# A change to a kernel

A Trainium2 kernel in raw Bass. Each change is traced through the code before it is run; then its result is given, and at the end why.

## The inputs

From the reference program:

~~~python
D_MODEL = 1024
BATCH = 1
SEQ = 256
DEPTH = 1
N_MEM = 256
D_MIX = D_MODEL
DN_HEADS = 4
DN_HEAD_DIM = 128
DN_WIDTH = DN_HEADS * DN_HEAD_DIM
CONV_WIDTH = 4
CHUNK = 64
S5_WIDTH = D_MIX - DN_WIDTH
S5_CH_PER_GROUP = 16
S5_GROUPS = S5_WIDTH // S5_CH_PER_GROUP
S5_STATE = 64
X_HEADS = 4
X_HEAD_DIM = D_MODEL // X_HEADS
D_FF = -(-8 * D_MODEL // (3 * 256)) * 256
EPS = 1e-6
OFF_Q = 0
OFF_K = OFF_Q + DN_WIDTH
OFF_V = OFF_K + DN_WIDTH
OFF_Z = OFF_V + DN_WIDTH
OFF_A = OFF_Z + DN_WIDTH
OFF_B = OFF_A + DN_HEADS
OFF_U = OFF_B + DN_HEADS
D_IN = OFF_U + S5_WIDTH
DEPTH_2 = 2
HEAD_DIM = 64
N_HEADS = D_MODEL // HEAD_DIM
N_SB_HEADS = N_HEADS // 2
N_MOBA_HEADS = N_HEADS - N_SB_HEADS
N_FOX_HEADS = N_HEADS
Q_BLOCK = 128
MOBA_BLOCK = 256
MOBA_TOPK = 3
ROPE_THETA = 10000.0
MEM_LEN = 256
XA_HEADS = 4
XA_HEAD_DIM = 64
XA_DIM = XA_HEADS * XA_HEAD_DIM
D_FF_2 = 2816
CONV_WIDTH_2 = 3
RMS_EPS = 1e-6
NEG_INF = -1e9
N_EVEN = (DEPTH_2 + 1) // 2
N_ODD = DEPTH_2 // 2
def setup_inputs(seed=0):
    out = dict(first_inputs(seed))
    for name, value in second_inputs(seed + 1).items():
        if name != "x":
            out[name + "_2"] = value
    return out
def setup_inputs(seed=0):
    import zlib
    import numpy as np
    out = dict(_drawn_inputs(seed))
    spreads = {}
    factors = {'norm_mix_g': 3.097,
     'dn_norm_g': 4.849,
     's5_a_re': 8.0,
     's5_a_im': 3.014,
     's5_b_re': 4.348,
     's5_b_im': 4.272,
     's5_c_re': 4.276,
     's5_c_im': 4.274,
     's5_log_dt': 3.15,
     's5_b_glu': 8.0,
     'norm_x_g': 8.0,
     'norm_mem_g': 8.0,
     'norm_ffn_g': 3.123,
     'norm_mix_g_2': 3.486,
     'norm_xa_g_2': 8.0,
     'norm_mem_g_2': 8.0,
     'norm_ffn_g_2': 2.951,
     'ffn_conv_b_2': 2.914,
     'final_norm_g_2': 2.791}
    for name, (base, spread) in spreads.items():
        noise = np.random.default_rng([zlib.crc32(name.encode()), seed]).standard_normal(out[name].shape)
        drawn = base * np.exp(spread * noise) if base else spread * noise
        out[name] = __import__('jax').numpy.asarray(drawn.astype(out[name].dtype))
    for name, factor in factors.items():
        out[name] = (out[name] * factor).astype(out[name].dtype)
    return out
~~~

## The kernel

This version passes the check below. Parts that the changes do not touch are left out, as marked.

~~~python
import itertools
from contextlib import ExitStack
import numpy as np
import concourse.bass as bass
from concourse import mybir
P = 128
T = 256
D = 1024
KD = D // P
TT = T // P
F32, F32R, BF16, I32 = mybir.dt.float32, mybir.dt.float32r, mybir.dt.bfloat16, mybir.dt.int32
ACT = mybir.ActivationFunctionType
# ... lines 13 to 15 left out
NF = 22
# ... lines 17 to 62 left out
SLOT = {x: s for s, x in enumerate(in_turn())}
ROW_OF = [ROW[name] + j for name, j in SLOT]
FIRST = {name: SLOT[name, 0] for name in ROW}
# ... lines 66 to 102 left out
NEXT_V = {"mx0": "ab_v", "mx1": "fox_v"}
# ... lines 104 to 147 left out
    half = 32
# ... lines 149 to 155 left out
class Signals:
    def __init__(self, nc, ctx, known):
        self.nc, self.ctx, self.known = nc, ctx, known
        self.sems, self.counts, self.events = {}, {}, {}
    def sem(self, label):
        if label not in self.sems:
            self.sems[label] = self.ctx.enter_context(self.nc.semaphore(label))
            self.counts[label] = 0
        return self.sems[label]
    def inc(self, label, *events, by=1):
        sem = self.sem(label)
        self.counts[label] += by
        for e in events:
            assert e not in self.events, e
            self.events[e] = (label, self.counts[label])
        return sem, by
    def at(self, event):
        if self.known is None:
            return self.sem("first_pass"), 1
        label, value = self.known[event]
        return self.sem(label), value
# ... lines 177 to 202 left out
def build(nc, io, known):
    with ExitStack() as ctx:
        sig = Signals(nc, ctx, known)
        inc, at, last = sig.inc, sig.at, sig.last
# ... lines 207 to 214 left out
        AH, AL = (A_PARTS[:, :, i, :] for i in range(2))
# ... lines 216 to 218 left out
        H = sb("h", [P, KD, T])
# ... lines 220 to 224 left out
        R, MR1, MR2 = (sb(n, [P, T])[:] for n in ("rstd", "mem_rstd1", "mem_rstd2"))
        RC = sb("rstd_cols", [P, 3, TT])
        SQ = sb("squares", [P, 2, T])
        SMALL = sb("small", [P, 512])
        ONES_D = sb("ones_d", [P, P])
# ... lines 230 to 232 left out
        PS = ctx.enter_context(nc.psum_tensor("banks", [P, 8, 512], F32))
        bank = [PS[:, i, :] for i in range(8)]
        def area(at_col, *shape):
            n = int(np.prod(shape))
            assert at_col + n <= ARENA_COLS, (at_col, n)
            v = ARENA[:, at_col:at_col + n]
            if len(shape) == 2:
                v = v.rearrange("p (a b) -> p a b", a=shape[0])
            if len(shape) == 3:
                v = v.rearrange("p (a b c) -> p a b c", a=shape[0], b=shape[1])
            return v
        def par(name, i=0, rows=slice(0, P), n=1):
            return PARS[rows, PAR[name] + i:PAR[name] + i + n]
        def con(name, w=None, at_=0, rows=slice(0, P)):
            c = CON[name] + at_
            return CONS[rows, c:c + w]
# ... lines 249 to 254 stand in the diff
        def sel(h, lo, n, w=P):
            return CONS[lo:lo + n, CON["ident"] + lo + h:CON["ident"] + lo + h + 1].to_broadcast([n, w])
# ... lines 257 to 262 left out
        A = (AH, AL)
# ... lines 264 to 306 left out
        GATE = sb("gates", [P, 2, T])
        SS = GATE[:, 0, :]
# ... lines 309 to 314 stand in the diff
        SBA = [area(7680 + 768 * i, 2, 384) for i in range(2)]
        SBM = [area(9216 + 768 * i, 2, 384) for i in range(2)]
# ... lines 317 to 334 left out
        def _(sp):
            sp.dma_start(PARS[:], io["pars"]).then_inc(*inc("pars_landed", "pars", by=16))
            sp.dma_start(H[:], io["x"]).then_inc(*inc("x_landed", "x", by=16))
            for s in range(SLOTS):
                if s == 2:
                    sp.dma_start(CONS[:], io["cons"]).then_inc(*inc("cons_landed", "cons", by=16))
                if s == 3:
                    sp.dma_start(BRE, io["b_re"]).then_inc(*inc("b_re_landed", "b_re", by=16))
                    sp.dma_start(BIM, io["b_im"]).then_inc(*inc("b_im_landed", "b_im", by=16))
                    sp.dma_start(CRE, io["c_re"]).then_inc(*inc("c_re_landed", "c_re", by=16))
                    sp.dma_start(CIM, io["c_im"]).then_inc(*inc("c_im_landed", "c_im", by=16))
                if s == 5:
                    sp.dma_start(MEM1, io["mem1"]).then_inc(*inc("mem1_landed", "mem1", by=16))
                    sp.dma_start(MEM2, io["mem2"]).then_inc(*inc("mem2_landed", "mem2", by=16))
                if s == FIRST["w_out"] + 6:
                    sp.wait_ge(*at(("o", 1)))
                    sp.dma_start(MEM2L, io["mem2"]).then_inc(*inc("mem2_again", "mem2l", by=16))
                if s == FIRST["ffn0"] + 8:
                    sp.wait_ge(*at(("h", "f0", 0)))
                    sp.dma_start(LATE, io["late"]).then_inc(*inc("late_landed", "late", by=16))
                    sp.dma_start(POSI, io["pos"].to_broadcast([P, T])).then_inc(*inc("pos_landed", "pos", by=16))
                if s >= RAW_SLOTS:
# ... lines 357 to 367 stand in the diff
            def acc_take(key):
                if ACC_BEFORE[key]:
# ... lines 370 to 412 left out
            def tok_slot(name, j, x, x_ready, sums=None, middle=None):
# ... lines 414 to 417 left out
                for b in range(8 * j // w, 8 * (j + 1) // w):
# ... lines 419 to 426 left out
                    for tt in range(TT):
                        out = acc((name, nh, tt))[:, 0:w * P]
                        cols = slice(tt * P, tt * P + P)
# ... lines 430 to 446 left out
            def rstd_cols(tag, src, b=bank[2]):
                pe.wait_ge(*at(("r", tag)))
                for tt in range(TT):
                    ins = tp(b[:, T + 32 * tt:T + 32 * tt + 32], src[0:32, tt * P:tt * P + P], ident[0:32, 0:32])
                ins.then_inc(*inc("sums_done", ("rc_ps", tag)))
# ... lines 452 to 551 left out
            def delta_y(l):
# ... lines 553 to 556 left out
                for n in range(8):
# ... lines 558 to 562 left out
                    elif l == 5:
                        for q in (0, 2):
                            ins = mm(b[BAND[q + 1], 32 * n:32 * n + 32], LT[BAND[q], n, 32 * q + 32:32 * q + 64],
                                     XC[BAND[q], n, :], start=True, stop=True, tile_position=(32 * q, 32 * q + 32),
                                     skip_group_check=True)
# ... lines 568 to 571 left out
            def delta_p(l):
# ... lines 573 to 585 left out
                for n in range(8):
                    if l == 5:
                        for q in (1, 3):
                            ins = mm(b[BAND[q - 1], 32 * n:32 * n + 32], Y5[BAND[q], n, :], XTC[BAND[q], n, :],
                                     start=True, stop=True, tile_position=(32 * q, 32 * q - 32),
                                     skip_group_check=True)
# ... lines 592 to 726 left out
            def x_turn(h):
# ... lines 728 to 732 left out
                ins.then_inc(*inc("turned_done", ("tp", "xa", h)))
# ... lines 734 to 753 left out
            late = lambda k: ("whole", "mem2l", k)
            fm("m_k1", 0, MEM2L, late, ahead_of={2: lambda: x_scores(3), 6: lambda: x_turn(2)})
# ... lines 756 to 769 stand in the diff
                        pe.wait_ge(*at(("row_scaled", tt, half)))
                        for m in range(4 * half, 4 * half + 4):
                            ins = tp(bank[4 * tt + m // 2][:, m % 2 * P:(m % 2 + 1) * P],
                                     VF[:, tt, m * P:(m + 1) * P], ident)
                            if m % 2:
                                ins.then_inc(*inc("turned_done", ("fin_turned", tt, m // 2)))
            def ffn(name, tag):
                s = FIRST[name]
                for f in range(NF + 1):
                    if f < NF:
                        for g in range(2):
                            out = acc_take((name, 2 * f + g))[:, 0:T]
                            slot_ready(s)
                            for k in range(KD):
# ... lines 784 to 791 left out
                                    ins = mm(out, w[1], BH[:, k, :], start=False, stop=k == KD - 1)
                                else:
# ... lines 794 to 821 stand in the diff
                        pe.wait_ge(*at((name, "rows_out", half, tt)))
                    for m in range(4 * half, 4 * half + 4):
                        for tt in range(TT):
                            ins = tp(bank[4 + m // 2][:, m % 2 * T + tt * P:m % 2 * T + (tt + 1) * P],
                                     VF[:, tt, m * P:(m + 1) * P], ident)
                        if m % 2:
                            ins.then_inc(*inc("turned_done", (name, "bank", m // 2)))
# ... lines 829 to 832 left out
            def pair_turn(tag, p):
# ... lines 834 to 837 left out
                ins.then_inc(*inc("turned_done", ("tp", tag, p)))
# ... lines 839 to 866 left out
            def sb_scores(p):
                pe.wait_ge(*at(("ab_q", "scaled", p)))
                pe.wait_ge(*at(("ab_k", "scaled", p)))
                if p == 0:
                    pe.wait_ge(*at(("rc", "mx0")))
                if p >= 2:
                    pe.wait_ge(*at(("sb_arg", p - 2)))
                for e, b in enumerate(pair_banks(p)):
                    mm(bank[b][:, 0:T], KF[HALF[e], p, 0:P], QF[HALF[e], p, :], start=True, stop=True,
                       skip_group_check=True)
                for e, b in enumerate(pair_banks(p)):
                    ins = mm(bank[b][:, T:T + P], KF[HALF[e], p, P:T], QF[HALF[e], p, P:T], start=False, stop=True,
                             skip_group_check=True)
                ins.then_inc(*inc("scores_done", ("s", "sb", p)))
            def sb_cum(p):
                pe.wait_ge(*at(("sb_sp", p)))
                for e, b in enumerate(pair_banks(p)):
                    M = SBM[p % 2][:, e, :]
                    mm(bank[b][:, 0:T], con("n_tri", P), M[:, 0:T], start=False, stop=True, skip_group_check=True)
                    mm(bank[b][:, P:T], con("n_ones", P), M[:, T:T + P], start=False, stop=True,
                       skip_group_check=True)
                    ins = mm(bank[b][:, T:T + P], con("n_tri", P), M[:, T:T + P], start=False, stop=True,
                             skip_group_check=True)
# ... lines 890 to 959 left out
            def memory_attention(l):
# ... lines 961 to 970 left out
                for h in range(4):
# ... lines 972 to 978 left out
                    ins.then_inc(*inc("turned_done", ("tp", tag, h)))
# ... lines 980 to 996 left out
            def fox_scores(p):
# ... lines 998 to 1005 left out
                for e, b in enumerate(pair_banks(p)):
                    pick = FOX_SEL[0:96, 2 * p + e:2 * p + e + 1]
                    for tt in range(TT):
                        out = bank[b][:, tt * P:tt * P + (tt + 1) * P]
                        mm(out, CB[0:96, 0, tt * P:(tt + 1) * P], pick.to_broadcast([96, (tt + 1) * P]),
                           start=False, stop=False, skip_group_check=True)
                        mm(out, pick.to_broadcast([96, P]), CB[0:96, 1, 0:(tt + 1) * P],
                           start=False, stop=False, skip_group_check=True)
                    ins = mask(b)
# ... lines 1015 to 1023 stand in the diff
                if u < 16:
# ... lines 1025 to 1032 stand in the diff
                    pair_turn("fox", FOX_TURN_AT[u])
                if u in FOX_VALUES_AT:
                    p = FOX_VALUES_AT[u]
                    pair_values("fox", p, ("pt", "fox", p), turned[p])
            residual("fox_o", B, lambda k: ("att_in", "fox", k), ahead_of={4: lambda: last_values("fox", "fox")})
            for m in range(2):
                fm("m_q1", m, A, lambda k: ("a_lo", "xa1", k), whole_sum="xa1")
# ... lines 1040 to 1043 left out
        def _(act):
            do = nc.scalar.activation
            done = [0]
            def ahead(s):
                while done[0] < ready_by(s):
                    n = SPLIT[done[0]]
                    act.wait_ge(*at(("w_raw", n)))
                    if done[0] >= SPLIT_SLOTS:
                        act.wait_ge(*at(("slot", SPLIT[done[0] - SPLIT_SLOTS])))
                    do(WHI[:, ring(n), :], RAW[:, n % RAW_SLOTS, :], ACT.Copy).then_inc(
                        *inc("w_hi_made", ("w_hi", n)))
                    done[0] += 1
            def ln_exp():
                act.preload_act_table_set("natural_log_exp_and_others")
            def silu_set():
                act.preload_act_table_set("silu_and_others")
            def square(tag, m, src, ready, scale=1.0):
# ... lines 1061 to 1065 left out
                do(dst, src, ACT.Square, scale=scale).then_inc(*inc("squares", ("sq", tag, m)))
            def hi(tag, m, x, src, ready, after=None, key="a_hi"):
# ... lines 1068 to 1070 left out
                do(x[0][:, m, :], src, ACT.Copy).then_inc(*inc("input_hi", (key, tag, m)))
            def hi_gained(tag, m, x, src, g, ready):
                act.wait_ge(*at(ready))
                do(x[0][:, m, :], src, ACT.Copy, scale=par(g, m)).then_inc(*inc("input_hi", ("a_hi", tag, m)))
            def rstd(tag, dst, src=None, label=None):
                act.wait_ge(*at(("sum", tag, KD - 1)))
                eps = con("eps", 1, rows=HALF[0]) if label else eps_c
                label = label or tag
                do(dst, bank[2][:, 0:T] if src is None else src, ACT.Ln, bias=eps).then_inc(*inc("rstd", ("r_ln", label)))
                act.wait_ge(*at(("r_ln", label)))
                do(dst, dst, ACT.Exp, scale=-0.5).then_inc(*inc("rstd", ("r", label)))
            def step(ins):
                ins.then_inc(*inc("scalar_step"))
                act.wait_ge(*last("scalar_step"))
            def s5_trig():
# ... lines 1086 to 1090 left out
                do(SMALL[:, 128:144], SMALL[:, 96:112], ACT.Sin, scale=-SIN_2PI, bias=par("half_pi")).then_inc(
# ... lines 1092 to 1094 left out
            do(SMALL[:, 0:16], par("log_dt", n=16), ACT.Exp).then_inc(*inc("s5_act", "s5_dt"))
            do(SMALL[0:4, 504:505], par("a_log", rows=slice(0, 4)), ACT.Exp).then_inc(*inc("s5_act", "exp_a_log"))
# ... lines 1097 to 1136 left out
            def tok_out(name, nh, dst, i, tts=range(TT)):
                w = min(SHAPE[name][1], 4) * P
                for tt in tts:
                    act.wait_ge(*at((name, nh, tt)))
                    do(dst[:, tt, nh * w:(nh + 1) * w], acc((name, nh, tt))[:, 0:w], ACT.Copy,
                       scale=RC[:, i, tt:tt + 1]).then_inc(
# ... lines 1143 to 1204 left out
            def delta_rhs():
                for half in range(2):
# ... lines 1207 to 1209 left out
                    for i in range(4):
                        h, c = 2 * half + i // 2, i % 2
                        ins = do(RHS[:, 2 * h + c, :], b[:, i * P:(i + 1) * P], ACT.Copy,
                                 scale=SMALL[:, 420 + 8 * c + 4 + h:420 + 8 * c + 5 + h])
                    ins.then_inc(*inc("delta_act", ("rhs", half), ("free", ("vt", half))))
                act.wait_ge(*at("kt"))
                for h in range(4):
                    ins = do(KDEC[:, h, :], turn["kt"][0][:, h * P:(h + 1) * P], ACT.Copy,
                             scale=SMALL[:, 436 + h:437 + h])
                ins.then_inc(*inc("delta_act", "kdec", ("free", "kt")))
            def glu_out(m):
                act.wait_ge(*at(("glu", m)))
                do(SG[:, m, :], acc(("glu", m))[:, 0:T], ACT.Sigmoid,
                   bias=par("b_glu", m)).then_inc(*inc("delta_act", ("sg", m), ("acc", ("glu", m))))
# ... lines 1224 to 1322 left out
            def exps(tag, h, key, o, dst, src):
                act.wait_ge(*at(("max", tag, key)))
                for tt in range(TT):
                    ins = do(dst[tt], src[tt], ACT.Exp, bias=SMALL[:, o + 2 * tt + h:o + 2 * tt + h + 1],
                             accum_out=SMALL[:, o + 4 + 2 * tt + h:o + 5 + 2 * tt + h])
# ... lines 1328 to 1347 left out
            def pair_exps(tag, p):
                if p >= 2 and (tag == "fox" or p >= 6):
                    act.wait_ge(*at(("tp", tag, p - 2)))
# ... lines 1351 to 1354 left out
            def pair_turned(tag, p):
                act.wait_ge(*at(("tp", tag, p)))
# ... lines 1357 to 1359 left out
                do(turned[p], PS[:, b:b + 2, 0:384], ACT.Copy).then_inc(*inc("probs_turned", ("pt", tag, p)))
# ... lines 1361 to 1365 left out
            def memory_turned(tag, h):
                act.wait_ge(*at(("tp", tag, h)))
                do(MPROBT[h // 2][:, h % 2, :, :], bank[2 + h].rearrange("p (a b) -> p a b", a=2), ACT.Copy).then_inc(
                    *inc("probs_turned", ("pt", tag, h)))
            def memory_attention(tag):
# ... lines 1371 to 1378 left out
                if tag == "xa0":
                    for tt in range(TT):
                        act.wait_ge(*at(("m_v1", 0, tt)))
                        do(VM[:, 1, tt, :], acc(("m_v1", 0, tt))[:, 0:T], ACT.Copy, scale=RC[:, 2, tt:tt + 1]).then_inc(
# ... lines 1383 to 1404 left out
            def rope_angles():
                act.wait_ge(*at("rope_arg"))
                do(SIN, RT, ACT.Sin).then_inc(*inc("rope_act", "sin"))
# ... lines 1408 to 1413 stand in the diff
                    silu_set()
                for f in range(NF + 1):
                    if f < NF:
                        for g in range(2):
                            ahead(s)
                            s += 1
                            if conv is not None:
# ... lines 1421 to 1423 left out
                                do(FC[:, 2 * (f % 2) + g, :], FS[:, 2 * (f % 3) + g, :], ACT.Identity,
                                   scale=par(f"cw{conv}", 88 + g * NF + f), bias=par(f"cb{conv}", g * NF + f)).then_inc(
# ... lines 1426 to 1439 left out
                    if f < NF:
                        if name == "ffn0" and f == 12:
                            rope_angles()
                        act.wait_ge(*at(("fa", tag, f)))
                        if f >= 3:
# ... lines 1445 to 1459 stand in the diff
                    do(VF[:, 0, 512 * half:512 * (half + 1)], bank[4 + 2 * half], ACT.Copy).then_inc(
                        *inc("ffn_rows", (name, "rows_out", half, 0)))
                for m in range(KD):
                    if g_next:
                        hi_gained(tag_next, m, A, H[:, m, :], g_next, ("h", tag_next, m))
                    square(tag_next, m, H[:, m, :], ("h", tag_next, m))
                    if tag_next in NEXT_V and m in (3, 5, 7):
# ... lines 1467 to 1477 left out
            do(second, second, ACT.Ln, bias=con("eps", 1, rows=HALF[0])).then_inc(*inc("rstd", "mx0_ln"))
            act.wait_ge(*at("mx0_ln"))
            do(second, second, ACT.Exp, scale=-0.5).then_inc(*inc("rstd", "mx0_second"))
            def sb_logs(p):
# ... lines 1482 to 1487 left out
                do(a, a, ACT.Exp, scale=-1.0).then_inc(*inc("sb_act"))
                act.wait_ge(*last("sb_act"))
                do(a, a, ACT.Ln, bias=one_c).then_inc(*inc("sb_act", ("sb_ln", p)))
            def sb_weights(p):
                act.wait_ge(*at(("sb_arg", p)))
                do(SBA[p % 2], SBA[p % 2], ACT.Exp).then_inc(*inc("sb_act", ("sb_a", p)))
            for u in range(20):
                ahead(SLOT[unit("ab", u)])
                if u == 2:
                    act.wait_ge(*at(("rc", "mx0")))
# ... lines 1498 to 1522 left out
            do(CK[0:96, :], CK[0:96, :], ACT.Exp, scale=-1.0).then_inc(*inc("rope_act"))
            act.wait_ge(*last("rope_act"))
            do(CK[0:96, :], CK[0:96, :], ACT.Ln, bias=one_c[0:96, :]).then_inc(*inc("rope_act", "fox_ln"))
            for u in range(1, 20):
                ahead(SLOT[unit("fox", u)])
                if u == 2:
                    act.wait_ge(*at(("rc", "mx1")))
# ... lines 1530 to 1536 left out
            tok_out("fox_v", 1, VF, 0, (0,))
# ... lines 1538 to 1540 left out
            plain("m_q1")
            memory_attention("xa1")
            residual("m_o1", "f2", "g2_ffn1")
# ... lines 1544 to 1569 stand in the diff
            done = [0]
            def ahead(s):
                while done[0] < ready_by(s):
                    n = SPLIT[done[0]]
                    if not lo_on_pool(n):
                        dve.wait_ge(*at(("w_hi", n)))
                        v.tensor_tensor(WLO[:, ring(n), :], RAW[:, n % RAW_SLOTS, :],
                                        WHI[:, ring(n), :].bitcast(F32), ALU.subtract).then_inc(
                            *inc("w_lo_made", ("w_lo", n)))
                    done[0] += 1
            def step(ins, *events, label="vector_step"):
                ins.then_inc(*inc(label, *events))
                dve.wait_ge(*last(label))
            def lo_gained(tag, m, x, src, g):
                dve.wait_ge(*at(("a_hi", tag, m)))
                v.scalar_tensor_tensor(x[1][:, m, :], src, par(g, m), x[0][:, m, :].bitcast(F32),
                                       ALU.mult, ALU.subtract).then_inc(*inc("input_lo", ("a_lo", tag, m)))
# ... lines 1587 to 1590 left out
            v.memset(ONES_D[:], 1.0 / D).then_inc(*inc("vector_step", "ones"))
# ... lines 1592 to 1608 left out
            for m in range(KD):
                v.tensor_scalar(XG[:, m, :], H[:, m, :], par("g_mix", m), None, ALU.mult).then_inc(
# ... lines 1611 to 1618 left out
            v.tensor_tensor(SQM[:, 0, :], SQM[:, 0, :], SQM[:, 1, :], ALU.add).then_inc(
# ... lines 1620 to 1728 left out
            def cols(tag, i, b=bank[2]):
                dve.wait_ge(*at(("rc_ps", tag)))
                v.tensor_copy(RC[:, i, :], b[:, T:T + 64].rearrange("p (a b) -> p a b", a=2)[:, :, 0]).then_inc(
                    *inc("rstd_cols", ("rc", tag)))
# ... lines 1733 to 2034 left out
            def v_out(block_):
                name = f"{block_}_v"
                dve.wait_ge(*at((name, 1, 1)))
                v.tensor_scalar(VF[:, 1, 512:1024], acc((name, 1, 1)), RC[:, 0, 1:2], None, ALU.mult).then_inc(
# ... lines 2039 to 2048 left out
            for u in range(1, KD + 1):
# ... lines 2050 to 2054 left out
                if u < KD:
                    ahead(FIRST["x_q"] + u)
# ... lines 2057 to 2059 left out
            x_norm(3)
            scaled("m_k1", 0, KM[:, 1, 0, :], MR2[:])
            x_lo(2)
# ... lines 2063 to 2068 stand in the diff
                dve.wait_ge(*at(("r", tag)))
                for f in range(NF + 1):
                    if f < NF:
                        for g in range(2):
# ... lines 2073 to 2079 left out
                            if conv is None:
                                step(v.tensor_reduce(x, acc(t).rearrange("p (h t) -> p t h", h=2), AX.X, ALU.add), ("acc", t),
                                     label="ffn_halves")
                                v.tensor_tensor(x, x, R[:], ALU.mult).then_inc(*inc("ffn_scaled", ("fs", tag, f, g)))
                            else:
                                v.tensor_tensor(x, acc(t)[:, 0:T], R[:], ALU.mult).then_inc(
# ... lines 2086 to 2116 left out
                    if f < NF:
                        dve.wait_ge(*at(("act_hi", tag, f)))
                        x, place = act_ring(name, f)
                        v.tensor_tensor(x[1][:, place, :], FA[:, f % 2, :], x[0][:, place, :].bitcast(F32),
                                        ALU.subtract).then_inc(*inc("ffn_act_lo", ("act_lo", tag, f)))
# ... lines 2122 to 2127 stand in the diff
                    v.tensor_copy(VF[:, 1, 512 * half:512 * (half + 1)], bank[5 + 2 * half]).then_inc(
                        *inc("ffn_rows_dve", (name, "rows_out", half, 1)))
                for m in range(KD):
                    if m % 2 == 0:
                        dve.wait_ge(*at((name, "bank", m // 2)))
                    step(v.tensor_tensor(H[:, m, :], H[:, m, :], bank[4 + m // 2][:, m % 2 * T:m % 2 * T + T], ALU.add),
                         ("h", tag_next, m), label="h_made")
# ... lines 2135 to 2159 left out
            dve.wait_ge(*at(("sum", "mx0", KD - 1)))
# ... lines 2161 to 2196 left out
            for u in range(1, 20):
# ... lines 2198 to 2218 left out
                if 1 <= u <= 8:
                    step(v.scalar_tensor_tensor(H[:, u - 1, :], H[:, u - 1, :], par("g_fin", u - 1), MR1,
                                                ALU.mult, ALU.mult), label="h_made")
# ... lines 2222 to 2224 left out
            residual("ab_o", "xa0", "g2_xa0")
            plain("m_q0", QF, "xa0", 0.125)
# ... lines 2227 to 2234 stand in the diff
            step(v.tensor_scalar(CQ[0:96, :], CQ[0:96, :], par("fox_b", rows=slice(0, 96)), None, ALU.add), "fox_x")
            ahead(SLOT["fox_f", 0])
            ahead(SLOT[unit("fox", 0)])
# ... lines 2238 to 2244 left out
                v.tensor_copy(FOX_SEL[r, :], CONS[r, CON["ident"] + 32 * i:CON["ident"] + 32 * i + 16])
# ... lines 2246 to 2251 left out
            step(v.tensor_scalar(CB[0:96, 1, :], CB[0:96, 0, :], -1.0, None, ALU.mult), "fox_c")
            ahead(SLOT[unit("fox", 1)])
# ... lines 2254 to 2261 stand in the diff
                    pair_max("fox", FOX_SCORES_AT[u - 1])
                ahead(SLOT[unit("fox", u)])
# ... lines 2264 to 2270 left out
            memory_attention("xa1")
            residual("m_o1", "f2", "g2_ffn1")
# ... lines 2273 to 2297 stand in the diff
            def step(ins, *events):
                ins.then_inc(*inc("pool_step", *events))
                pool.wait_ge(*last("pool_step"))
# ... lines 2301 to 2303 left out
            a_re, a_im = par("a_re", n=16), par("a_im", n=16)
# ... lines 2305 to 2343 left out
            for m in range(1, KD):
                for i, tag in enumerate(("mem2", "mem1")):
                    pool.wait_ge(*at(("sq", tag, m)))
                    if m > 1:
                        pool.wait_ge(*at(("ssq", tag, m - 1)))
                    g.tensor_tensor(MEM_SQ[:, i, :], MEM_SQ[:, i, :], SQ[:, sq_slot(tag, m), :], ALU.add).then_inc(
                        *inc("mem_squares_summed", ("ssq", tag, m)))
# ... lines 2351 to 2353 left out
            def square_sum(tag, m):
                pool.wait_ge(*at(("sq", tag, m)))
                if m > 1:
# ... lines 2357 to 2363 stand in the diff
                        square_sum(sums_before[n], m)
                lo_part(n)
        return sig.events
def delta_banks(bank):
    steps = [("l2", i) for i in range(4)] + [("gb", 0), ("gb", 1), "g_cols", "b_cols", ("bb", 0), ("bb", 1)]
    for half in range(2):
# ... lines 2370 to 2443 left out
def kernel(**inputs):
# ... lines 2445 to 2456 left out
    parts = [
# ... lines 2458 to 2471 left out
    def put(name, x, rows=P):
# ... lines 2473 to 2508 left out
    def built(known):
        nc = bacc.Bacc("TRN2", target_bir_lowering=False, num_devices=1)
        io = {n: nc.dram_tensor(f"in_{n}", x.shape, mybir.dt.from_np(x.dtype), kind="ExternalInput").ap()
              for n, x in arrays.items()}
        io["out"] = nc.dram_tensor("out_h", (P, KD, T), F32, kind="ExternalOutput").ap()
        return nc, build(nc, io, known)
    _, events = built(None)
# ... lines 2516 to 2519 left out
~~~

## The check

Each version is built for the chip and then run in the instruction-level simulator with its race detector on. The run must end, and the outputs must be finite and agree with the reference within bounds. A version can fail by a data race, a semaphore race, a deadlock, NaN or inf, wrong values, a read of memory that it has not written, or a refusal by the build. The simulator fills memory that was never written with NaN and refuses most reads of bytes that still belong to an earlier tile.

## Change 1, to the kernel above

~~~diff
--- before.py
+++ after.py
@@ -249,6 +249,7 @@
         HALF = (slice(0, 64), slice(64, 128))
         G_FIN2 = SMALL[:, 484:492]
         ROW_SMALL = SMALL[:, 0:16]
+        BY_ROWS = ("ffn1", "ffn2")
         FIN_BOTH = [area(15488, 7, P)[:, i, :] for i in range(7)] + [area(18432, P)]
         ident = con("ident", P)
         eps_c, one_c, half_pi_c = con("eps", 1), con("one", 1), con("half_pi", 1)
@@ -309,6 +310,8 @@
         O_RSTD = [ORN[:, 0, :], ORN[:, 1, :], GATE[:, 0, :], GATE[:, 1, :]]
         QF, KF, VF = area(0, KD, T), area(2048, KD, T), area(4096, TT, D)
         SQM = area(0, KD, T)
+        RDIAG = area(0, 2, P)
+        ROW_SQ = area(256, D)
         XPROB = area(6144, 2, 2, T)
         XPROBT = area(7168, 2, 2, T)
         PROB = [area(6144 + 768 * i, 2, 384) for i in range(2)]
@@ -357,11 +360,12 @@
                     sp.wait_ge(*at(("slot" if whole(s - RAW_SLOTS) else "w_lo", s - RAW_SLOTS)))
                 sp.dma_start(RAW[:, s % RAW_SLOTS, :], io_w[ROW_OF[s]]).then_inc(
                     *inc(f"w_landed{s % RAW_SLOTS}", ("w_raw", s), by=16))
-            for c in range(4):
-                m = slice(2 * c, 2 * c + 2)
-                sp.wait_ge(*at(("out", c)))
-                sp.dma_start(io["out"][:, m, :], H[:, m, :]).then_inc(*inc("out_stored", ("stored", c), by=16))
-            sp.wait_ge(*at(("stored", 3)))
+            for tt in range(TT):
+                for c in (0, 2, 1, 3):
+                    m, t = slice(2 * c, 2 * c + 2), slice(tt * P, (tt + 1) * P)
+                    sp.wait_ge(*at(("out", tt, c)))
+                    sp.dma_start(io["out"][:, m, t], H[:, m, t]).then_inc(*inc("out_stored", ("stored", tt, c), by=16))
+            sp.wait_ge(*at(("stored", 1, 3)))
         @block.tensor
         def _(pe):
             mm, tp = nc.tensor.matmul, nc.tensor.transpose
@@ -756,14 +760,24 @@
             x_values(2)
             fm("m_k1", 1, MEM2L, late, ahead_of={2: lambda: x_turn(3), 6: lambda: x_values(3)})
             residual("x_o", A, lambda k: ("att_in", "xa", k))
-            def rows_of_h():
-                pe.wait_ge(*at(("h", "f2", KD - 1)))
+            def rows_of_h(name, tag):
+                pe.wait_ge(*at(("h", tag, KD - 1)))
                 for half in range(2):
                     for tt in range(TT):
                         for k in range(4):
                             ins = tp(bank[4 + 2 * half + tt][:, k * P:(k + 1) * P],
                                      H[:, 4 * half + k, tt * P:(tt + 1) * P], ident)
-                        ins.then_inc(*inc("turned_done", ("h_rows", half, tt)))
+                        ins.then_inc(*inc("turned_done", ("h_rows", name, half, tt)))
+            def rows_to_tiles(name):
+                for half in range(2):
+                    for tt in range(TT):
+                        pe.wait_ge(*at(("row_sum", name, tt, half)))
+                    for m in range(4 * half, 4 * half + 4):
+                        for tt in range(TT):
+                            ins = tp(bank[4 + m // 2][:, m % 2 * T + tt * P:m % 2 * T + (tt + 1) * P],
+                                     VF[:, tt, m * P:(m + 1) * P], ident)
+                        if m % 2:
+                            ins.then_inc(*inc("turned_done", (name, "bank", m // 2)))
             def rows_turned():
                 for tt in range(TT):
                     for half in range(2):
@@ -794,28 +808,32 @@
                                     ins = three(out, blocks(s, k), pair(A, k), k == 0, k == KD - 1)
                             ins.then_inc(*inc("product_done", ("slot", s), (name, f, g)))
                             s += 1
-                            if name == "ffn2" and f == 0 and g == 0:
-                                rows_of_h()
+                            if name in BY_ROWS and f == 0 and g == 0:
+                                rows_of_h(name, tag)
                             if f == 0 and g == 0 and tag not in SUMMED_BY_POOL:
                                 whole_mean_square(tag)
                     for d in down_after(f):
                         slot_ready(s)
                         pe.wait_ge(*at(("act_lo", tag, d)))
-                        by_token = name == "ffn2" and f == NF
-                        for half, tt in ((0, 0), (1, 0), (0, 1), (1, 1)) if by_token else ((0, 0), (0, 1), (1, 0), (1, 1)):
-                            if name == "ffn2" and d == 0:
-                                pe.wait_ge(*at(("h_rows_out", half, tt)))
+                        by_rows = name in BY_ROWS and f == NF
+                        for half, tt in ((0, 0), (1, 0), (0, 1), (1, 1)) if name == "ffn2" and f == NF else \
+                                ((0, 0), (0, 1), (1, 0), (1, 1)):
+                            if name in BY_ROWS and d == 0:
+                                pe.wait_ge(*at(("h_rows_out", name, half, tt)))
                             ins = three(bank[4 + 2 * half + tt], blocks(s, 4 * half, 4),
                                         pair(*act_ring(name, d), slice(tt * P, (tt + 1) * P)), d == 0, f == NF, weights_move=True)
-                            if by_token and (half, tt) != (1, 1):
+                            if by_rows and (half, tt) != (1, 1):
                                 ins.then_inc(*inc("product_done", (name, "row", tt, half)))
-                            if f == NF and not by_token and (half, tt) == (0, 1):
+                            if f == NF and not by_rows and (half, tt) == (0, 1):
                                 ins.then_inc(*inc("product_done", (name, "rows", 0)))
                         ins.then_inc(*inc("product_done", ("slot", s), (name, "down", d),
-                                          *([(name, "row", 1, 1) if by_token else (name, "rows", 1)] if f == NF else [])))
+                                          *([(name, "row", 1, 1) if by_rows else (name, "rows", 1)] if f == NF else [])))
                         s += 1
                 if name == "ffn2":
                     rows_turned()
+                    return
+                if name in BY_ROWS:
+                    rows_to_tiles(name)
                     return
                 for half in range(2):
                     for tt in range(TT):
@@ -1015,9 +1033,12 @@
                 ins.then_inc(*inc("scores_done", ("s", "fox", p)))
             for j in range(4):
                 tok_slot("fox_v", j, A, lambda k: ("a_lo", "mx1", k))
-            pe.wait_ge(*at(("ssq", "mx1", KD - 1)))
-            mm(bank[2][:, 0:T], ONES_D[:], SQM[:, 0, :], start=True, stop=True).then_inc(
-                *inc("sums_done", ("sum", "mx1", KD - 1)))
+            pe.wait_ge(*at("mx1_diag"))
+            for tt in range(TT):
+                ins = mm(bank[2][:, tt * P:(tt + 1) * P], ONES_D[:], RDIAG[:, tt, :], start=tt == 0, stop=True,
+                         skip_group_check=True)
+            ins.then_inc(*inc("sums_done", "mx1_r_ps"))
+            pe.wait_ge(*at(("h_back", 3)))
             fm("fox_f", 0, A, lambda k: ("a_lo", "mx1", k))
             for u in range(20):
                 name, m = unit("fox", u)
@@ -1025,8 +1046,6 @@
                     fm(name, m, A, lambda k: ("a_lo", "mx1", k))
                 else:
                     tok_slot(name, m, A, lambda k: ("a_lo", "mx1", k))
-                if u == 1:
-                    rstd_cols("mx1", R)
                 if u in FOX_SCORES_AT:
                     fox_scores(FOX_SCORES_AT[u])
                 if u in FOX_TURN_AT:
@@ -1408,6 +1427,20 @@
                 do(COS, RT, ACT.Abs).then_inc(*inc("rope_act"))
                 act.wait_ge(*last("rope_act"))
                 do(COS, COS, ACT.Sin, scale=-1.0, bias=half_pi_c).then_inc(*inc("rope_act", "cos"))
+            def row_stats(name, tt, out, *events):
+                parts = (0, 1) if tt == 0 else (1,)
+                for half in parts:
+                    act.wait_ge(*at(("row_sum", name, tt, half)))
+                    c = 2 * tt + half
+                    cols = slice(512 * half, 512 * (half + 1)) if tt == 0 else slice(0, D)
+                    step(do(ROW_SQ[:, 0:cols.stop - cols.start], VF[:, tt, cols],
+                            ACT.Square, scale=1.0 / 32, accum_out=ROW_SMALL[:, c:c + 1]))
+                    if tt == 0 and half == 0:
+                        do(ROW_SMALL[:, 4:5], ROW_SMALL[:, c:c + 1], ACT.Identity, bias=eps_c).then_inc(*inc("scalar_step"))
+                step(do(ROW_SMALL[:, 6 + tt:7 + tt], ROW_SMALL[:, 2 * tt + 1:2 * tt + 2], ACT.Ln,
+                        bias=ROW_SMALL[:, 4:5] if tt == 0 else eps_c))
+                do(out, ROW_SMALL[:, 6 + tt:7 + tt], ACT.Exp, scale=-0.5).then_inc(
+                    *inc("rstd", ("r_row", name, tt), *events))
             def ffn(name, tag, tag_next, g_next, conv=None):
                 s = FIRST[name]
                 if conv is None:
@@ -1445,15 +1478,34 @@
                             act.wait_ge(*at((name, "down", f - 3)))
                         x, place = act_ring(name, f)
                         do(x[0][:, place, :], FA[:, f % 2, :], ACT.Copy).then_inc(*inc("ffn_act_hi", ("act_hi", tag, f)))
-                    if name == "ffn2" and f == 0:
+                    if name in BY_ROWS and f == 0:
                         for half in range(2):
                             for tt in range(TT):
-                                act.wait_ge(*at(("h_rows", half, tt)))
+                                act.wait_ge(*at(("h_rows", name, half, tt)))
                                 do(VF[:, tt, 512 * half:512 * (half + 1)], bank[4 + 2 * half + tt], ACT.Copy).then_inc(
-                                    *inc("ffn_rows", ("h_rows_out", half, tt)))
+                                    *inc("ffn_rows", ("h_rows_out", name, half, tt)))
                     if f == NF - 1:
                         ahead(s - 1)
                 if name == "ffn2":
+                    return
+                if name in BY_ROWS:
+                    v0 = SLOT[NEXT_V[tag_next], 0]
+                    for m in range(KD):
+                        if m % 2 == 0:
+                            act.wait_ge(*at((name, "bank", m // 2)))
+                        do(A[0][:, m, :], bank[4 + m // 2][:, m % 2 * T:m % 2 * T + T], ACT.Copy,
+                           scale=par(g_next, m)).then_inc(*inc("input_hi", ("a_hi", tag_next, m)))
+                        if m == 3:
+                            ahead(v0)
+                    ahead(v0 + 1)
+                    for c in range(4):
+                        do(H[:, 2 * c:2 * c + 2, :].rearrange("p a b -> p (a b)"), bank[4 + c], ACT.Copy).then_inc(
+                            *inc("h_back", ("h_back", c)))
+                    ahead(v0 + 2)
+                    ln_exp()
+                    for tt in range(TT):
+                        row_stats(name, tt, RC[:, 0, tt:tt + 1], *([("rc", tag_next)] if tt else []))
+                    ahead(v0 + 3)
                     return
                 for half in range(2):
                     act.wait_ge(*at((name, "rows", half)))
@@ -1544,26 +1596,14 @@
             ffn("ffn2", "f2", "fin2", None, conv=1)
             ln_exp()
             for tt in range(TT):
-                for half in range(2):
-                    act.wait_ge(*at(("row_sum", tt, half)))
-                    c = 2 * tt + half
-                    step(do(SQM[:, 2 * c:2 * c + 2, :].rearrange("p a b -> p (a b)"), VF[:, tt, 512 * half:512 * (half + 1)],
-                            ACT.Square, scale=1.0 / 32, accum_out=ROW_SMALL[:, c:c + 1]))
-                    if half == 0:
-                        do(ROW_SMALL[:, 4 + tt:5 + tt], ROW_SMALL[:, c:c + 1], ACT.Identity, bias=eps_c).then_inc(
-                            *inc("scalar_step"))
-                step(do(ROW_SMALL[:, 6 + tt:7 + tt], ROW_SMALL[:, 2 * tt + 1:2 * tt + 2], ACT.Ln,
-                        bias=ROW_SMALL[:, 4 + tt:5 + tt]))
-                do(ROW_SMALL[:, 8 + tt:9 + tt], ROW_SMALL[:, 6 + tt:7 + tt], ACT.Exp, scale=-0.5).then_inc(
-                    *inc("rstd", ("r_row", tt)))
+                row_stats("ffn2", tt, ROW_SMALL[:, 8 + tt:9 + tt])
             for tt in range(TT):
                 for c in (1, 3):
                     act.wait_ge(*at(("fin_turned", tt, c)))
                     for m in (2 * c, 2 * c + 1):
                         ins = do(H[:, m, tt * P:(tt + 1) * P], bank[4 * tt + c][:, m % 2 * P:(m % 2 + 1) * P],
                                  ACT.Copy, scale=par("g2_fin", m))
-                    if tt == 1:
-                        ins.then_inc(*inc("out_made", ("out", c)))
+                    ins.then_inc(*inc("out_made", ("out", tt, c)))
         @block.vector
         def _(dve):
             v = nc.vector
@@ -2063,6 +2103,11 @@
             x_lo(3)
             scaled("m_k1", 1, KM[:, 1, 1, :], MR2[:])
             residual("x_o", "f0", "g_ffn")
+            def row_add(name, tt, half):
+                dve.wait_ge(*at((name, "row", tt, half)))
+                row = VF[:, tt, 512 * half:512 * (half + 1)]
+                v.tensor_tensor(row, row, bank[4 + 2 * half + tt], ALU.add).then_inc(
+                    *inc("h_made", ("row_sum", name, tt, half)))
             def ffn(name, tag, tag_next, g_next, conv=None):
                 s = FIRST[name]
                 ahead(s)
@@ -2122,6 +2167,16 @@
                     if f == NF - 1:
                         ahead(s - 1)
                 if name == "ffn2":
+                    return
+                if name in BY_ROWS:
+                    for half in range(2):
+                        for tt in range(TT):
+                            row_add(name, tt, half)
+                    for m in range(KD):
+                        lo_gained(tag_next, m, A, bank[4 + m // 2][:, m % 2 * T:m % 2 * T + T], g_next)
+                        if m in (1, 3):
+                            ahead(s - 1 + m // 2)
+                    ahead(SLOT[NEXT_V[tag_next], 2])
                     return
                 for half in range(2):
                     dve.wait_ge(*at((name, "rows", half)))
@@ -2227,8 +2282,13 @@
             memory_attention("xa0")
             residual("m_o0", "f1", "g2_ffn0")
             ffn("ffn1", "f1", "mx1", "g2_mix1", conv=0)
+            dve.wait_ge(*at(("rc", "mx1")))
+            for tt in range(TT):
+                ins = v.tensor_scalar(RDIAG[:, tt, :], ident, RC[:, 0, tt:tt + 1], float(D), ALU.mult, ALU.mult)
+            ins.then_inc(*inc("mx1_r", "mx1_diag"))
             ahead(SLOT["fox_v", 3])
-            dve.wait_ge(*at(("r", "mx1")))
+            dve.wait_ge(*at("mx1_r_ps"))
+            step(v.tensor_copy(R[:], bank[2][:, 0:T]), ("r", "mx1"))
             dve.wait_ge(*at(("fox_f", 0)))
             step(v.tensor_tensor(CQ[0:96, :], acc(("fox_f", 0))[0:96, 0:T], R[0:96, :], ALU.mult),
                  ("acc", ("fox_f", 0)))
@@ -2254,8 +2314,6 @@
             for u in range(2, 20):
                 if u <= 16:
                     q_or_k("fox", u - 1)
-                if u == 2:
-                    cols("mx1", 0)
                 if u - 2 in FOX_SCORES_AT:
                     pair_norm("fox", FOX_SCORES_AT[u - 2])
                 if u - 1 in FOX_SCORES_AT:
@@ -2273,25 +2331,24 @@
             ffn("ffn2", "f2", "fin2", None, conv=1)
             for tt in range(TT):
                 for half in range(2):
-                    dve.wait_ge(*at(("ffn2", "row", tt, half)))
-                    row = VF[:, tt, 512 * half:512 * (half + 1)]
-                    step(v.tensor_tensor(row, row, bank[4 + 2 * half + tt], ALU.add), ("row_sum", tt, half),
-                         label="h_made")
-            for tt in range(TT):
-                dve.wait_ge(*at(("r_row", tt)))
+                    row_add("ffn2", tt, half)
+            def scale_rows(tt):
+                dve.wait_ge(*at(("r_row", "ffn2", tt)))
                 for half in range(2):
                     row = VF[:, tt, 512 * half:512 * (half + 1)]
                     v.tensor_scalar(row, row, ROW_SMALL[:, 8 + tt:9 + tt], None, ALU.mult).then_inc(
                         *inc("h_made", ("row_scaled", tt, half)))
+            def out_tiles(tt, c):
+                dve.wait_ge(*at(("fin_turned", tt, c)))
+                for m in (2 * c, 2 * c + 1):
+                    ins = v.tensor_scalar(H[:, m, tt * P:(tt + 1) * P],
+                                          bank[4 * tt + c][:, m % 2 * P:(m % 2 + 1) * P],
+                                          par("g2_fin", m), None, ALU.mult)
+                ins.then_inc(*inc("h_made", ("out", tt, c)))
             for tt in range(TT):
+                scale_rows(tt)
                 for c in (0, 2):
-                    dve.wait_ge(*at(("fin_turned", tt, c)))
-                    for m in (2 * c, 2 * c + 1):
-                        ins = v.tensor_scalar(H[:, m, tt * P:(tt + 1) * P],
-                                              bank[4 * tt + c][:, m % 2 * P:(m % 2 + 1) * P],
-                                              par("g2_fin", m), None, ALU.mult)
-                    if tt == 1:
-                        ins.then_inc(*inc("h_made", ("out", c)))
+                    out_tiles(tt, c)
         @block.gpsimd
         def _(pool):
             g = nc.gpsimd
@@ -2357,7 +2414,7 @@
                     pool.wait_ge(*at(("ssq", tag, m - 1)))
                 to, more = (SS, SQ[:, sq_slot(tag, m), :]) if tag in SUMMED else (SQM[:, 0, :], SQM[:, m, :])
                 g.tensor_tensor(to, to, more, ALU.add).then_inc(*inc("pool_squares_summed", ("ssq", tag, m)))
-            sums_before = {FIRST["ffn1"]: "f1", SLOT["fox_v", 0]: "mx1", FIRST["ffn2"]: "f2"}
+            sums_before = {FIRST["ffn1"]: "f1", FIRST["ffn2"]: "f2"}
             for n in SPLIT:
                 if n in sums_before:
                     for m in range(1, KD):
~~~

### Trace

**Step 1. The hunks.**
- Views: `RDIAG = area(0, 2, P)` covers arena columns 0 to 255 and `ROW_SQ = area(256, D)` covers 256 to 1279. Both alias `QF`/`SQM` (0 to 2047). `BY_ROWS` is a Python tuple.
- SP: eight stores keyed `("out", tt, c)`, on semaphore `out_stored`.
- PE: `rows_of_h(name, tag)`, new `rows_to_tiles`, and by-row down products on banks 4 to 7, now for `ffn1` too. Two diagonal products into bank 2 and a wait on `("h_back", 3)`; `rstd_cols("mx1", R)` goes.
- ACT: `row_stats`, and a new `ffn1` tail that writes `A[0]`, `H` and `RC`.
- DVE: `row_add`, a new `ffn1` tail, `RDIAG`, `R` copied from bank 2, and the final scaling reordered.
- Pool: the `mx1` square sum goes.

**Step 2. Early row copy in `ffn1`.** After f=0, g=0 PE runs `rows_of_h`. For half 0, tt 0, `H[:, 0..3, 0:128]` goes to bank 4; the last trip, half 1, tt 1, goes to bank 7. ACT waits `("h_rows", name, half, tt)`, copies to `VF`, and signals `h_rows_out`. Does the down product overwrite a bank before its copy? At d=0 PE waits `("h_rows_out", name, half, tt)` for that very bank. `VF` (4096 to 6143) is now live through all of `ffn1`. The placement by `act_ring(name, d)` and of `FS` and `FC` is left out, so an overlap for `ffn1` can be neither shown nor excluded.

**Step 3. Row sums and transposes back.** At f=NF PE orders `ffn1` as (0,0), (0,1), (1,0), (1,1); the first three signal `(name, "row", tt, half)` and the last signals row 1,1 with its slot. DVE's `row_add` takes half 0 tt 0 (bank 4), half 0 tt 1 (bank 5), then banks 6 and 7: the same order. `rows_to_tiles` for half 0 waits both half-0 sums, then writes m=0..3 into banks 4 and 5, precisely the two already read. For half 1, m=4..7 go to banks 6 and 7, again after both sums. Tile m=5, tt=1 lands at bank 6, columns 384 to 511; the readers use `m % 2 * T`, which is 256 to 511. Layouts agree.

**Step 4. Readers of banks 4 to 7.** ACT waits `(name, "bank", m // 2)`, makes `A[0][:, m]`, and signals `a_hi`. DVE's `lo_gained` waits it and reads the same bank with one PSUM tensor input, which is legal. With DVE on m=0, ACT may read m=1 in bank 4; later `h_back` 0 may also meet a DVE read. Are two reads a fault? The Trainium skill's PSUM page says a ScalarE read and a VectorE read of one bank and quadrant can collide on hardware. No write is involved, so no data hazard exists; whether the detector counts read against read is not shown. This stays open as a real risk.

**Step 5. `H` and the next writers of those banks.** ACT copies bank 4+c into `H[:, 2c:2c+2, :]`; 512 columns are two tiles of 256, correct for c=0 and c=3. Old readers of `H` include `rows_of_h`, which ACT has waited for. The next DVE use of `H` is the `fox_o` residual, fed by PE products issued after PE's `pe.wait_ge(*at(("h_back", 3)))`. The four `fox_v` slots precede that wait. The trailing four come in the unit loop, so only half nh=0 is accumulated early, in two accumulators. Their banks are left out; the `ffn` accumulators cannot be 4 to 7 during the down products, but `fox_v`'s placement is not printed.

**Step 6. `row_stats` arithmetic.** tt=0, half 0: square with scale 1/32 puts sum/1024 in column 0, and Identity adds eps into column 4. Half 1 goes to column 1, and its `step` waits the latest `scalar_step`, so column 4 has landed too. Ln takes column 1 with bias column 4; Exp with -0.5 gives the reciprocal root. For tt=1, `parts` is `(1,)`: one 1024-wide square into column 3, then Ln with `eps_c`. It waits only `("row_sum", name, 1, 1)`; is half 0 covered? Both are DVE increments of `h_made`, and half 0 of tt 1 comes earlier in either order, so the later count includes it. Input `VF[:, 1, 0:1024]` is complete.

**Step 7. Scratch.** `ROW_SQ` is written after row sums, so after every `ffn1` down product; the old `mx1` squares used `SQM` at this point. DVE writes `RDIAG` only after `("rc", "mx1")`, and the two views are disjoint. `QF` is refilled from products scaled by `R`, after `mx1_r_ps`.

**Step 8. `R` through the diagonal.** `RDIAG[k, tt, t]` is ident times RC times 1024. `ONES_D` holds 1/1024, so the product gives RC of token t on every partition. The first product has start true; the second writes columns 128 to 255 with start false. By the Trainium skill's PSUM page the first clears the bank's bits, so the second overwrites. DVE copies bank 2 into `R` with a `step` and signals `("r", "mx1")`. Later bank-2 writers that need scaled queries follow that copy.

**Step 9. Names removed.** `("ssq", "mx1", ...)`, `("sum", "mx1", ...)`, `rc_ps` and `("h", "mx1", m)` lose their makers. Their printed waits go as well: PE's `ssq`, DVE's `cols`, Pool's entry in `sums_before`. The old maker of `("r", "mx1")` must sit in left-out ACT lines; the early `return` skips the old tail, but its place cannot be read. `("rc", "mx1")` is made by the tt=1 Exp, once.

**Step 10. Possible cycle.** DVE waits `rc` before `ahead(SLOT["fox_v", 3])`. ACT reaches `rc` after `ahead(v0 + 2)`, and DVE has run `ahead(SLOT[NEXT_V[tag_next], 2])` before waiting. PE needs `fox_v` 3 before the diagonal; DVE signals `mx1_diag`, runs `ahead(SLOT["fox_v", 3])`, and only then waits `mx1_r_ps`. ACT runs `ahead(v0 + 3)` right after `rc`. No circle in the printed lines.

**Step 11. The ending.** DVE scales tt 0, waits `fin_turned` (0,0) and (0,2), then scales tt 1. PE turns tt 0 into banks 0 to 3 needing only tt-0 scaling, and tt 1 into banks 4 to 7 after all row adds. ACT signals c=1 and 3, DVE c=0 and 2, for both tt; SP waits each of the eight. The final wait, `("stored", 1, 3)`, is the last increment, count 128, so it demands every store in full.

**Step 12. Weighing.** No certain fault appears. The remaining risks are the paired ACT and DVE reads of a bank (a conflict, if reads count) and hidden placements of `act_ring` and `fox_v`. The riskiest new access is ACT's late copy of banks 4 to 7 into `H`, closed for the later products by `pe.wait_ge(*at(("h_back", 3)))`. The forecast is a pass, with a data race the likeliest alternative.

Verdict before the run: it passes the check (chance of passing: 69 in 100).

### Result

The version failed with a data race.

~~~text
PsumBankConflict: PSUM bank conflict (core 0): DVE READ(banks) and the earlier Activation READ(banks) both use PSUM bank 4, partitions 0-31, and nothing orders them: the earlier instruction is Activation instruction #720 and engine DVE is only synchronized with Activation instructions through #719.
Prior Instruction I-11668 : ACT Activation out=[dt.float32r@a_parts_set+512:[[4096, 128], [1, 256]]] in=[dt.float32@banks_set+2304:[[4096, 128], [1, 256]], 0, dt.float32@pars_set+49:[[581, 128], [1, 1]], 0] func=ActivationFunctionType.Copy  update:S[input_hi]++1
Current Instruction I-14804 : DVE TensorScalarPtr wait:S[input_hi]>=61 out=[dt.float32r@a_parts_set+256:[[4096, 128], [1, 256]]] in=[dt.float32@banks_set+2048:[[4096, 128], [1, 256]], dt.float32@pars_set+48:[[581, 128], [1, 1]], dt.float32@a_parts_set:[[4096, 128], [1, 256]]] op0=AluOpType.mult reverse0=False op1=AluOpType.subtract reverse1=False apply_transpose=False is_tensor_scalar_addr=False is_scalar_tensor_tensor=True is_tensor_tensor_scan=False negate_second_output=False  update:S[input_lo]++1
~~~

## Trying a fix

Step 4 found it: Activation #720 (I-11668) reads tile m=1 in bank 4, while DVE I-14804 reads m=0 there, synchronized only through #719. `h_back` repeats the slip. Only ACT should read banks 4 to 7, with DVE reading `H`, which adds no ACT wait.

~~~diff
--- before.py
+++ after.py
@@ -1494,4 +1494,6 @@
                         if m % 2 == 0:
                             act.wait_ge(*at((name, "bank", m // 2)))
+                            do(H[:, m:m + 2, :].rearrange("p a b -> p (a b)"), bank[4 + m // 2], ACT.Copy).then_inc(
+                                *inc("h_back", ("h_back", m // 2)))
                         do(A[0][:, m, :], bank[4 + m // 2][:, m % 2 * T:m % 2 * T + T], ACT.Copy,
                            scale=par(g_next, m)).then_inc(*inc("input_hi", ("a_hi", tag_next, m)))
@@ -1499,7 +1501,4 @@
                             ahead(v0)
                     ahead(v0 + 1)
-                    for c in range(4):
-                        do(H[:, 2 * c:2 * c + 2, :].rearrange("p a b -> p (a b)"), bank[4 + c], ACT.Copy).then_inc(
-                            *inc("h_back", ("h_back", c)))
                     ahead(v0 + 2)
                     ln_exp()
@@ -2174,5 +2173,7 @@
                             row_add(name, tt, half)
                     for m in range(KD):
-                        lo_gained(tag_next, m, A, bank[4 + m // 2][:, m % 2 * T:m % 2 * T + T], g_next)
+                        if m % 2 == 0:
+                            dve.wait_ge(*at(("h_back", m // 2)))
+                        lo_gained(tag_next, m, A, H[:, m, :], g_next)
                         if m in (1, 3):
                             ahead(s - 1 + m // 2)
~~~

After the transposes only ACT reads banks 4 to 7; DVE takes the same fp32 values from `H`, after `("h_back", c)` and `a_hi`. ACT writes `H` after the waits on `h_rows` and the bank, so its older readers are done. Each new DVE wait names an increment that ACT makes before the matching `a_hi`, so no circle arises. The four `h_back` counts stay. A second fault hidden in the left-out placements remains the main risk. Chance of passing: 80 in 100.

The patched version passed the check.

The run confirms that the patch cures the bank conflict under this check; it was not run on a chip. "Only ACT should read banks 4 to 7" holds for the stretch after the transposes alone: DVE's `row_add` reads those banks earlier, ordered by PE's waits. The patch gives up the shared bank reads: DVE's `lo_gained` waits for the copy into `H`, which now precedes the matching `a_hi`.

## Why change 1 failed

By the Trainium skill's PSUM page, two engines may not access one bank × quadrant together, reads included. Before the change ACT drained `bank[4 + 2 * half]` and DVE `bank[5 + 2 * half]`, and of these two only DVE read the transposed tiles. By that page a run on a chip goes wrong when the reads overlap: `PSUM_COLLISION`, with mostly wrong data.

The trace in hindsight. Step 4 had the exact pair, "With DVE on m=0, ACT may read m=1 in bank 4", and left it open: "No write is involved, so no data hazard exists; whether the detector counts read against read is not shown." The first half is false: the PSUM page measures ScalarE-read with VectorE-read raising the error on 20 of 20 executes, disjoint columns included, and colliding readers mostly get wrong data. The result counts the conflict as a data race.

The code leaves the pair unordered: `if m % 2 == 0:` gives ACT's m=1 no wait at all, and `lo_gained` waits only `("a_hi", tag, m)`, which names ACT's read of the same m, never the next.

Step 12 repeats the slip with "No certain fault appears" and "if reads count". It also named the late copy into `H` as riskiest, closed for the later products by `pe.wait_ge(*at(("h_back", 3)))`; that orders PE and does nothing between ACT's reads and DVE's `lo_gained` reads of a bank. The patched version moves that copy ahead of the `a_hi` reads and has DVE wait for it.

The trace named no definite fault.

To carry over. When a change makes two of TensorE, ScalarE and VectorE access one PSUM bank, check that every pair of their accesses to the same quadrant of it is ordered, reads and disjoint columns included: a semaphore on one read of a bank does not cover the same engine's next read of that bank.
